# A change to a kernel

A Trainium2 kernel in Tile. Each change is traced through the code before it is run; then its result is given, and at the end why.

## The inputs

From the reference program:

~~~python
D_MODEL = 1024
BATCH = 1
SEQ = 256
DEPTH = 1
N_META = 16
D_MIX = D_MODEL
D_SC = D_MIX // 2
D_CF = D_MIX - D_SC
N_GROUPS_SC = 8
N_GROUPS_CF = 8
SC_WIDTH = 3
CF_WIDTH = 31
D_IN = 3 * D_SC + 2 * D_CF
PEER_HEADS = 8
PEER_N_KEYS = 128
PEER_N_EXPERTS = PEER_N_KEYS * PEER_N_KEYS
PEER_D_KEY = 256
PEER_D_HALF = PEER_D_KEY // 2
PEER_TOPK = 16
PEER_CHUNK = 256
EPS = 1e-6
CHUNK = 64
QBLK = 128
SB_HEADS = 8
SB_HEAD_DIM = D_MODEL // SB_HEADS
DF_HEADS = 8
DF_HEAD_DIM = D_MODEL // (2 * DF_HEADS)
SB_W = SB_HEADS * SB_HEAD_DIM
DF_QK_W = DF_HEADS * 2 * DF_HEAD_DIM
DF_V_W = DF_HEADS * 2 * DF_HEAD_DIM
IN_W = 3 * SB_W + 2 * DF_QK_W + DF_V_W
D_FF = -(-(8 * D_MODEL) // (3 * 256)) * 256
_drawn_inputs = setup_inputs
def setup_inputs(seed=0):
    out = dict(first_inputs(seed))
    for name, value in second_inputs(seed + 1).items():
        if name != "x":
            out[name + "_2"] = value
    return out
def setup_inputs(seed=0):
    import zlib
    import numpy as np
    out = dict(_drawn_inputs(seed))
    spreads = {}
    factors = {'out_norm_g_sc': 2.881,
     'b_gate_2': 2.723,
     'lam_q1_2': 3.552,
     'subln_g_2': 2.677,
     'cf_ln_g': 3.081,
     'cf_ln_b': 2.971,
     'out_norm_g_cf': 3.904,
     'norm_ffn_g': 3.926}
    for name, (base, spread) in spreads.items():
        noise = np.random.default_rng([zlib.crc32(name.encode()), seed]).standard_normal(out[name].shape)
        drawn = base * np.exp(spread * noise) if base else spread * noise
        out[name] = __import__('jax').numpy.asarray(drawn.astype(out[name].dtype))
    for name, factor in factors.items():
        out[name] = (out[name] * factor).astype(out[name].dtype)
    return out
~~~

## The kernel

This version passes the check below.

~~~python
from contextlib import ExitStack
import concourse.bass as bass
import concourse.tile as tile
from concourse import mybir
from concourse.masks import make_identity
from concourse._compat import with_exitstack
F32 = mybir.dt.float32
F32R = mybir.dt.float32r
I32 = mybir.dt.int32
U32 = mybir.dt.uint32
AF = mybir.ActivationFunctionType
ALU = mybir.AluOpType
AX = mybir.AxisListType
PSUM = bass.MemoryType.PSUM
DRAM = bass.MemoryType.DRAM
P = 128
D = 1024
NM = 16
T = 256
L = NM + T
KC = D // P
NH = 8
NK = 128
TOPK = 16
CW = 31
SCW = 3
NFF = 22
EPS = 1e-6
BIG = 1.0e30
NEG_MAX = -3.4028234663852886e38
AHEAD = 400
XN = 1
_VECS = [
    ("norm_mix_g", 8), ("norm_mix_g_2", 8), ("b_gate_2", 16),
    ("sc_conv_w", 12), ("cf_conv_w", 124), ("cf_conv_b", 4), ("cf_ln_g", 4), ("cf_ln_b", 4),
    ("out_norm_g_sc", 4), ("out_norm_g_cf", 4), ("subln_g_2", 1),
]
_OFF, _n = {}, 0
for _name, _w in _VECS:
    _OFF[_name] = _n
    _n += _w
NV = _n
@with_exitstack
def two_blocks(ctx, tc, x, feats, vecs, w_in, w_out, w_q, keys, u, v, final_g, meta2, w_in2, lams, w_gate,
               w_br_sb, w_br_df, w_out2, w_fg, w_fu, w_fd, final_g2, gains, out):
    nc = tc.nc
    const = ctx.enter_context(tc.tile_pool(name="const", bufs=1))
    wraw = ctx.enter_context(tc.tile_pool(name="wraw", bufs=5))
    whi = ctx.enter_context(tc.tile_pool(name="whi", bufs=3))
    wlo = ctx.enter_context(tc.tile_pool(name="wlo", bufs=3))
    dram = ctx.enter_context(tc.tile_pool(name="dram", bufs=1, space=DRAM))
    pacc = ctx.enter_context(tc.tile_pool(name="pacc", bufs=1, space=PSUM))
    pmm = ctx.enter_context(tc.tile_pool(name="pmm", bufs=4, space=PSUM))
    def phase(name):
        st = ExitStack()
        pool = st.enter_context(tc.tile_pool(name=name, bufs=1, reuse_waits="tile"))
        return st, pool
    def mm_tile(name):
        return pmm.tile([P, 512], F32, tag="mm", name=name)
    turn = [0]
    def at_tile(name):
        turn[0] += 1
        return pacc.tile([P, 512], F32, tag=f"a{turn[0] % 4}", name=name)
    def acc_tiles(name):
        return [pacc.tile([P, 512], F32, tag=f"a{i}", name=f"{name}{i}") for i in range(4)]
    def rows(ap, i):
        return ap[i * P:(i + 1) * P, :]
    units = []
    for c in range(4):
        units += [rows(w_in, 16 + c), rows(w_in, 12 + c)]
    for c in range(4):
        units += [rows(w_in, 8 + c), rows(w_in, c), rows(w_in, 4 + c)]
    units += [rows(w_out, c) for c in range(8)]
    ROUTE = 10
    nu = 0
    for hd in range(NH):
        units += [rows(w_q, 2 * hd), rows(w_q, 2 * hd + 1)]
        units += [rows(u, nu + j) for j in range(ROUTE)]
        nu += ROUTE
    units += [rows(u, i) for i in range(nu, NK)]
    units += [rows(v, i) for i in range(NK)]
    for base in (0, 24):
        for hd in range(NH):
            units += [rows(w_in2, base + hd), rows(w_in2, base + 8 + hd), rows(w_in2, base + 16 + hd)]
    units += [rows(w_gate, m) for m in range(16)]
    units += [rows(w_br_sb, m) for m in range(KC)]
    units += [rows(w_br_df, 0)]
    for m in range(1, KC):
        units += [rows(w_br_df, m), rows(w_out2, m - 1)]
    units += [rows(w_out2, KC - 1)]
    units += [rows(w_fg, 0), rows(w_fu, 0)]
    for m in range(1, NFF):
        units += [rows(w_fg, m), rows(w_fu, m), rows(w_fd, m - 1)]
    units += [rows(w_fd, NFF - 1)]
    loaded, ready, used = [], [], [0]
    held, latest = [], {}
    def queued(after):
        st = ExitStack()
        for i in after:
            st.enter_context(tc.issue_after(i.ins))
        return st
    def load_to(n):
        while len(loaded) < min(n, len(units)):
            i = len(loaded)
            raw = wraw.tile([P, D], F32, tag="raw", name=f"raw{i}")
            nc.sync.dma_start(raw, units[i])
            loaded.append(raw)
    def split_to(n):
        while len(ready) < min(n, len(units)):
            i = len(ready)
            with queued(held):
                hi = whi.tile([P, D], F32R, tag="hi", name=f"hi{i}")
                latest["hi"] = nc.scalar.activation(hi, loaded[i], AF.Copy)
                lo = wlo.tile([P, D], F32R, tag="lo", name=f"lo{i}")
                latest["lo"] = nc.vector.tensor_tensor(lo, loaded[i], hi.bitcast(F32), op=ALU.subtract)
            ready.append((hi, lo))
    def unit(ahead=2):
        n = used[0]
        used[0] += 1
        load_to(n + 5)
        split_to(n + 1 + ahead)
        held.clear()
        return ready[n]
    def mm_w(ps, a, cols):
        hi, lo = unit()
        ahi, alo = a
        for k in range(KC):
            ks = slice(k * P, (k + 1) * P)
            nc.tensor.matmul(ps, hi[:, ks], ahi[:, k, cols], start=(k == 0), stop=False)
            nc.tensor.matmul(ps, hi[:, ks], alo[:, k, cols], start=False, stop=False)
            nc.tensor.matmul(ps, lo[:, ks], ahi[:, k, cols], start=False, stop=(k == KC - 1))
    def mm_a(acc, ahi, alo, first, last):
        hi, lo = unit(1 if last else 2)
        for t in range(2):
            ts = slice(t * P, (t + 1) * P)
            for b in range(2):
                bs = slice(b * 512, (b + 1) * 512)
                ps = acc[2 * t + b]
                nc.tensor.matmul(ps, ahi[:, ts], hi[:, bs], start=first, stop=False)
                nc.tensor.matmul(ps, ahi[:, ts], lo[:, bs], start=False, stop=False)
                nc.tensor.matmul(ps, alo[:, ts], hi[:, bs], start=False, stop=last)
    def col(name, i):
        o = _OFF[name] + i
        return vec[:, o:o + 1]
    def sq_sum(pool, src, n, name, junk):
        ss = pool.tile([P, 2], F32, tag=f"{name}_ss", name=f"{name}_ss")
        for b in range(2):
            bs = slice(b * 512, (b + 1) * 512)
            nc.scalar.activation(junk[:n, bs], src[:n, bs], AF.Square, accum_out=ss[:n, b:b + 1])
        return ss
    def rstd(ss, n):
        nc.vector.tensor_scalar(ss[:n, 0:1], ss[:n, 0:1], 1.0 / D, EPS, op0=ALU.mult, op1=ALU.add)
        latest["root"] = nc.scalar.activation(ss[:n, 1:2], ss[:n, 1:2], AF.Sqrt, bias=ss[:n, 0:1], scale=1.0 / D)
        nc.vector.reciprocal(ss[:n, 1:2], ss[:n, 1:2])
        return ss[:, 1:2]
    def rms_rstd(pool, src, n, name, junk):
        return rstd(sq_sum(pool, src, n, name, junk), n)
    def norm_feat(xn, src, rs, g, n, dst, c0, name):
        ahi, alo = dst
        for half in range(2):
            hs = slice(half * 512, (half + 1) * 512)
            nc.vector.scalar_tensor_tensor(xn[:n, hs], src[:n, hs], rs[:n], g[:n, hs], op0=ALU.mult, op1=ALU.mult)
            ps = mm_tile(f"tr_{name}_{half}")
            for j in range(4):
                c = 4 * half + j
                nc.tensor.transpose(ps[:, j * n:(j + 1) * n], xn[:n, c * P:(c + 1) * P], ident[:n, :n])
            pj = ps[:, :4 * n].rearrange("p (a b) -> p a b", a=4)
            o = (slice(None), slice(4 * half, 4 * half + 4), slice(c0, c0 + n))
            ends = (nc.scalar.activation(ahi[o], pj, AF.Copy),
                    nc.vector.tensor_tensor(alo[o], pj, ahi[o].bitcast(F32), op=ALU.subtract))
        held[:] = ends
    def meta_tile(pool, src, name):
        m = pool.tile([P, KC, NM], F32, tag=f"{name}_m", name=f"{name}_m")
        nc.sync.dma_start(m, src)
        return m
    def meta_feat(pool, m, gname, dst, name):
        sq = pool.tile([P, KC, NM], F32, tag=f"{name}_q", name=f"{name}_q")
        nc.scalar.activation(sq, m, AF.Square)
        ps = at_tile(f"{name}_s")
        for c in range(KC):
            nc.tensor.matmul(ps[:, :NM], ones, sq[:, c, :], start=(c == 0), stop=(c == KC - 1))
        yield
        rs = pool.tile([P, NM], F32, tag=f"{name}_r", name=f"{name}_r")
        nc.scalar.activation(rs, ps[:, :NM], AF.Sqrt, bias=eps, scale=1.0 / D)
        nc.vector.reciprocal(rs, rs)
        o = _OFF[gname]
        g = vec[:, o:o + KC].unsqueeze(2).broadcast_to((P, KC, NM))
        nc.vector.tensor_tensor(m, m, rs.unsqueeze(1).broadcast_to((P, KC, NM)), op=ALU.mult)
        nc.vector.tensor_tensor(m, m, g, op=ALU.mult)
        nc.scalar.activation(dst[0], m, AF.Copy)
        nc.vector.tensor_tensor(dst[1], m, dst[0].bitcast(F32), op=ALU.subtract)
    def first():
        return tc.high_priority(offset=AHEAD)
    def table(func):
        tc.keep_in_program_order(nc.scalar.preload_act_table(func))
    def gain_row(pool, i, tag, queue):
        g = pool.tile([P, D], F32, tag=tag, name=f"gain{i}")
        queue.dma_start(g, gains[i:i + 1, :].broadcast_to((P, D)))
        return g
    ctx.enter_context(tc.manual_schedule(engines={nc.tensor.engine, nc.sync.engine}))
    s_x, px = phase("px")
    s_c, pc = phase("pc")
    nc.scalar.preload_act_table(AF.Sqrt)
    xt = [px.tile([P, D], F32, tag=f"x{t}", name=f"x{t}") for t in range(2)]
    vec = const.tile([P, NV], F32, tag="vec", name="vec")
    nc.sync.dma_start(vec, vecs)
    xf = pc.tile([P, KC, L], F32, tag="xf", name="xf")
    for c in range(0, KC, 2):
        nc.sync.dma_start(xf[:, c:c + 2, :], feats[:, c:c + 2, :])
        if c == 0:
            load_to(1)
    load_to(5)
    ones = const.tile([P, P], F32, tag="ones", name="ones")
    nc.vector.memset(ones, 1.0)
    eps = const.tile([P, 1], F32, tag="eps", name="eps")
    nc.vector.memset(eps, EPS)
    ident = const.tile([P, P], F32, tag="ident", name="ident")
    make_identity(nc, ident)
    xT = (pc.tile([P, KC, L], F32R, tag="xThi", name="xThi"), pc.tile([P, KC, L], F32R, tag="xTlo", name="xTlo"))
    junk = pc.tile([P, D], F32, tag="junk", name="junk")
    sq = pc.tile([P, KC, L], F32, tag="sq", name="sq")
    for c in range(KC):
        g = col("norm_mix_g", c)
        nc.scalar.activation(xT[0][:, c, :], xf[:, c, :], AF.Copy, scale=g)
        nc.vector.scalar_tensor_tensor(xT[1][:, c, :], xf[:, c, :], g, xT[0][:, c, :].bitcast(F32),
                                       op0=ALU.mult, op1=ALU.subtract)
        if c == 1:
            split_to(1)
        if c % 2:
            nc.scalar.activation(sq[:, c - 1:c + 1, :], xf[:, c - 1:c + 1, :], AF.Square)
    for c in range(2, KC, 2):
        nc.gpsimd.tensor_tensor(sq[:, 0:2, :], sq[:, 0:2, :], sq[:, c:c + 2, :], op=ALU.add)
    nc.gpsimd.tensor_tensor(sq[:, 0, :], sq[:, 0, :], sq[:, 1, :], op=ALU.add)
    rs1 = pc.tile([P, L], F32, tag="rs1", name="rs1")
    rs2 = pc.tile([P, L], F32, tag="rs2", name="rs2")
    def x_norm():
        ps = at_tile("x_ss")
        nc.tensor.matmul(ps[:, :L], ones, sq[:, 0, :], start=True, stop=True)
        with first():
            nc.scalar.activation(rs1, ps[:, :L], AF.Sqrt, bias=eps, scale=1.0 / D)
            nc.vector.reciprocal(rs1, rs1)
        nc.gpsimd.tensor_tensor(rs2, rs1, rs1, op=ALU.mult)
    up = pc.tile([P, 4, CW - 1 + L], F32, tag="up", name="up")
    nc.gpsimd.memset(up[:, :, :CW - 1], 0.0)
    cv = pc.tile([P, 4, SCW - 1 + L], F32, tag="cv", name="cv")
    nc.gpsimd.memset(cv[:, :, :SCW - 1], 0.0)
    bg = pc.tile([P, 4, T], F32, tag="bg", name="bg")
    inv = pc.tile([P, P], F32, tag="inv", name="inv")
    nc.gpsimd.memset(inv, 1.0 / 512)
    gd = dram.tile([NK * NK * T, 1], F32, tag="gd", name="gd")
    zero = pc.tile([P, 1024], F32, tag="zero", name="zero")
    nc.gpsimd.memset(zero, 0.0)
    gz = gd.rearrange("(i p f) o -> i p (f o)", p=P, f=1024)
    zleft = list(range(NK * NK * T // (P * 1024)))
    def zero_fill(n):
        for _ in range(min(n, len(zleft))):
            nc.sync.dma_start(gz[zleft.pop()], zero)
    def proj(name, c0=0):
        zero_fill(1 if used[0] > 2 else 0)
        ps = mm_tile(name)
        mm_w(ps[:, :L - c0], xT, slice(c0, L))
        if used[0] == XN:
            x_norm()
        if used[0] == 15:
            for t in range(2):
                nc.sync.dma_start(xt[t], x[t * P:(t + 1) * P, :])
        drip(DRIP)
        if used[0] > 2:
            more_diag(3)
        return ps
    cf = pc.tile([P, 4, T], F32, tag="cf", name="cf")
    PEC = {2: 8, 3: CW}
    DRIP = 4
    diag = {c: pc.tile([P, n, P], F32, tag=f"diag{c}", name=f"diag{c}") for c, n in PEC.items()}
    taps = []
    def conv_vector(c, k):
        src = up[:, c, NM + k:NM + k + T]
        w = col("cf_conv_w", 4 * k + c)
        if k == 0:
            nc.scalar.activation(cf[:, c, :], src, AF.Identity, bias=col("cf_conv_b", c), scale=w)
        else:
            nc.vector.scalar_tensor_tensor(cf[:, c, :], src, w, cf[:, c, :], op0=ALU.mult, op1=ALU.add)
    def drip(n):
        for c, k in taps[:n]:
            conv_vector(c, k)
        del taps[:n]
    dleft = [(c, k) for c in PEC for k in range(PEC[c])]
    def more_diag(n):
        for c, k in dleft[:n]:
            with queued([latest["hi"]]):
                nc.scalar.activation(diag[c][:, k, :], ident, AF.Copy, scale=col("cf_conv_w", 4 * k + c))
        del dleft[:n]
    def conv_tensor(c):
        ps = at_tile(f"conv{c}")
        for k in range(PEC[c]):
            nc.tensor.matmul(ps[:, :T], diag[c][:, k, :], up[:, c, NM + k:NM + k + T], start=(k == 0), stop=(k == PEC[c] - 1))
        nc.scalar.activation(cf[:, c, :], ps[:, :T], AF.Identity, bias=col("cf_conv_b", c))
    for c in range(4):
        pg = proj(f"gg{c}")
        sg = pc.tile([P, L], F32, tag="sg", name=f"sg{c}", bufs=2)
        pa = proj(f"ga{c}")
        nc.vector.tensor_tensor(sg, pg[:, :L], rs1, op=ALU.mult)
        nc.scalar.activation(sg, sg, AF.Sigmoid)
        nc.gpsimd.tensor_tensor(sg, sg, rs1, op=ALU.mult)
        nc.vector.tensor_tensor(up[:, c, CW - 1:], pa[:, :L], sg, op=ALU.mult)
        taps.extend((c, k) for k in range(PEC.get(c, 0), CW))
    ysc = pc.tile([P, 4, T], F32, tag="ysc", name="ysc")
    def short(c):
        pcg = proj(f"cg{c}")
        sc = pc.tile([P, L], F32, tag="sg", name=f"scg{c}", bufs=2)
        nc.vector.tensor_tensor(sc, pcg[:, :L], rs2, op=ALU.mult)
        pxv = proj(f"xv{c}")
        nc.vector.tensor_tensor(cv[:, c, SCW - 1:], pxv[:, :L], sc, op=ALU.mult)
        pbg = proj(f"bg{c}", NM)
        nc.vector.tensor_tensor(bg[:, c, :], pbg[:, :T], rs1[:, NM:], op=ALU.mult)
        nc.vector.tensor_scalar(ysc[:, c, :], cv[:, c, NM:NM + T], col("sc_conv_w", c), None, op0=ALU.mult)
        for k in range(1, SCW):
            nc.vector.scalar_tensor_tensor(ysc[:, c, :], cv[:, c, NM + k:NM + k + T], col("sc_conv_w", 4 * k + c),
                                           ysc[:, c, :], op0=ALU.mult, op1=ALU.add)
        nc.vector.tensor_tensor(ysc[:, c, :], ysc[:, c, :], bg[:, c, :], op=ALU.mult)
    conv_tensor(2)
    short(0)
    short(1)
    short(2)
    conv_tensor(3)
    short(3)
    drip(len(taps))
    m2T = (const.tile([P, KC, NM], F32R, tag="m2hi", name="m2hi"), const.tile([P, KC, NM], F32R, tag="m2lo", name="m2lo"))
    for _ in meta_feat(pc, meta_tile(pc, meta2, "m2"), "norm_mix_g_2", m2T, "m2"):
        pass
    csq = pc.tile([P, 4, T], F32, tag="csq", name="csq")
    def norm_mean():
        mean = at_tile("ln_mean")
        for c in range(4):
            nc.tensor.matmul(mean[:, :T], inv, cf[:, c, :], start=(c == 0), stop=(c == 3))
        for c in range(4):
            nc.vector.tensor_tensor(cf[:, c, :], cf[:, c, :], mean[:, :T], op=ALU.subtract)
            nc.scalar.activation(csq[:, c, :], cf[:, c, :], AF.Square)
    def norm_var():
        var = at_tile("ln_var")
        for c in range(4):
            nc.tensor.matmul(var[:, :T], inv, csq[:, c, :], start=(c == 0), stop=(c == 3))
        rln = pc.tile([P, T], F32, tag="rln", name="rln")
        nc.scalar.activation(rln, var[:, :T], AF.Sqrt, bias=eps)
        nc.vector.reciprocal(rln, rln)
        for c in range(4):
            nc.vector.tensor_tensor(cf[:, c, :], cf[:, c, :], rln, op=ALU.mult)
            nc.scalar.activation(cf[:, c, :], cf[:, c, :], AF.Silu, bias=col("cf_ln_b", c), scale=col("cf_ln_g", c))
    gf = gain_row(pc, 1, "gf", nc.sync)
    h = xt
    for br, (y, gname) in enumerate(((ysc, "out_norm_g_sc"), (cf, "out_norm_g_cf"))):
        ysq = pc.tile([P, 4, T], F32, tag=f"ysq{br}", name=f"ysq{br}")
        yhi = pc.tile([P, 4, T], F32R, tag=f"yhi{br}", name=f"yhi{br}")
        ylo = pc.tile([P, 4, T], F32R, tag=f"ylo{br}", name=f"ylo{br}")
        with first():
            for c in range(4):
                nc.scalar.activation(yhi[:, c, :], y[:, c, :], AF.Copy, scale=col(gname, c))
                nc.vector.scalar_tensor_tensor(ylo[:, c, :], y[:, c, :], col(gname, c), yhi[:, c, :].bitcast(F32),
                                               op0=ALU.mult, op1=ALU.subtract)
            for c in range(4):
                nc.scalar.activation(ysq[:, c, :], y[:, c, :], AF.Square)
        acc = [mm_tile(f"wo{i}") for i in range(4)] if br == 0 else acc_tiles("wo1_")
        for c in range(4):
            zero_fill(2)
            mm_a(acc, yhi[:, c], ylo[:, c], c == 0, c == 3)
            if br == 0 and c == 0:
                with first():
                    norm_mean()
            if br == 0 and c == 1:
                with first():
                    norm_var()
            if c == 2 * br:
                pss = at_tile(f"pss{br}") if br == 0 else mm_tile(f"pss{br}")
                for t in range(2):
                    for c_ in range(4):
                        nc.tensor.matmul(pss[:, t:t + 1], ysq[:, c_, t * P:(t + 1) * P], ones[:, :1],
                                         start=(c_ == 0), stop=(c_ == 3))
                rs = pc.tile([P, 2], F32, tag=f"rsb{br}", name=f"rsb{br}")
                nc.scalar.activation(rs, pss[:, :2], AF.Sqrt, bias=eps, scale=1.0 / 512)
                nc.vector.reciprocal(rs, rs)
        with first():
            for t in range(2):
                for b in range(2):
                    bs = slice(b * 512, (b + 1) * 512)
                    nc.vector.scalar_tensor_tensor(h[t][:, bs], acc[2 * t + b], rs[:, t:t + 1],
                                                   h[t][:, bs], op0=ALU.mult, op1=ALU.add)
    hsave = dram.tile([T, D], F32, tag="hsave", name="hsave")
    hT = (const.tile([P, KC, T], F32R, tag="hThi", name="hThi"), const.tile([P, KC, T], F32R, tag="hTlo", name="hTlo"))
    for t in range(2):
        hn = pc.tile([P, D], F32, tag=f"xn{t}", name=f"hn{t}")
        with first():
            rs = rms_rstd(pc, h[t], P, f"r1_{t}", junk)
            norm_feat(hn, h[t], rs, gf, P, hT, t * P, f"h{t}")
        nc.gpsimd.dma_start(hsave[t * P:(t + 1) * P, :], h[t])
    s_c.close()
    s_x.close()
    s_a, pa = phase("pa")
    act = [pa.tile([P, 4, T], F32, tag=f"act{i}", name=f"act{i}") for i in range(NK // 4)]
    s_r, pr = phase("pr")
    io16 = pr.tile([P, TOPK], F32, tag="io16", name="io16")
    nc.gpsimd.iota(io16, [[1, TOPK]], base=0, channel_multiplier=0, allow_small_or_imprecise_dtypes=True)
    tok = pr.tile([P, 2, TOPK], F32, tag="tok", name="tok")
    nc.gpsimd.iota(tok, [[P, 2], [0, TOPK]], base=0, channel_multiplier=1, allow_small_or_imprecise_dtypes=True)
    rounds = [[]]
    lam = const.tile([P, 1], F32, tag="lam", name="lam")
    sg8 = const.tile([P, 1], F32, tag="sg8", name="sg8")
    def lam_parts():
        lm = pr.tile([P, 4, 64], F32, tag="oh", name="lm")
        nc.gpsimd.dma_start(lm, lams.broadcast_to((P, 4, 64)))
        ls = pr.tile([P, 2], F32, tag="ls", name="ls")
        nc.vector.tensor_tensor(lm[:, 0:4:2], lm[:, 0:4:2], lm[:, 1:4:2], op=ALU.mult)
        nc.vector.tensor_reduce(ls, lm[:, 0:4:2], axis=AX.X, op=ALU.add)
        le = pr.tile([P, 2], F32, tag="le", name="le")
        nc.scalar.activation(le, ls, AF.Exp)
        nc.vector.scalar_tensor_tensor(lam, le[:, 0:1], 0.8 - 0.6, le[:, 1:2], op0=ALU.add, op1=ALU.subtract)
        nc.vector.tensor_scalar(sg8, col("subln_g_2", 0), 1.0 - (0.8 - 0.6), None, op0=ALU.mult)
    def route(hd):
        kt = pr.tile([P, 2, P], F32, tag="kt", name=f"kt{hd}", bufs=2)
        nc.sync.dma_start(kt, keys[:, 2 * hd:2 * hd + 2, :])
        qT = []
        for half in range(2):
            ps = mm_tile(f"q{hd}{half}")
            mm_w(ps[:, :T], hT, slice(0, T))
            q = pr.tile([P, T], F32, tag="qT", name=f"qT{hd}{half}", bufs=2)
            nc.scalar.activation(q, ps[:, :T], AF.Copy)
            qT.append(q)
        yield
        s = pr.tile([P, 2, 2, P], F32, tag="s", name=f"s{hd}", bufs=2)
        pss = mm_tile(f"sc{hd}")
        pv = pss.rearrange("p (t f n) -> p t f n", t=2, f=2)
        for t in range(2):
            for half in range(2):
                nc.tensor.matmul(pv[:, t, half, :], qT[half][:, t * P:(t + 1) * P], kt[:, half, :], start=True, stop=True)
        nc.scalar.activation(s, pv, AF.Copy)
        vv = pr.tile([P, 2, 2, TOPK], F32, tag="vv", name=f"vv{hd}", bufs=2)
        iu = pr.tile([P, 2, 2, TOPK], U32, tag="iu", name=f"iu{hd}", bufs=2)
        def top16(src, val, idx):
            nc.vector.max(val[:, 0:8], src)
            nc.vector.max_index(idx[:, 0:8], val[:, 0:8], src)
            nc.vector.match_replace(src, val[:, 0:8], src, NEG_MAX)
            nc.vector.max(val[:, 8:16], src)
            nc.vector.max_index(idx[:, 8:16], val[:, 8:16], src)
        for t in range(2):
            for half in range(2):
                top16(s[:, t, half, :], vv[:, t, half, :], iu[:, t, half, :])
            yield
        ifl = pr.tile([P, 2, 2, TOPK], F32, tag="ifl", name=f"ifl{hd}", bufs=2)
        nc.vector.tensor_copy(ifl, iu)
        cand = pr.tile([P, 2, TOPK, TOPK], F32, tag="cand", name=f"cand{hd}")
        vals = pr.tile([P, 2, TOPK], F32, tag="vals", name=f"vals{hd}", bufs=2)
        pos = pr.tile([P, 2, TOPK], U32, tag="pos", name=f"pos{hd}", bufs=2)
        for t in range(2):
            nc.vector.tensor_tensor(cand[:, t], vv[:, t, 0, :].unsqueeze(2).broadcast_to((P, TOPK, TOPK)),
                                    vv[:, t, 1, :].unsqueeze(1).broadcast_to((P, TOPK, TOPK)), op=ALU.add)
            top16(cand[:, t].rearrange("p a b -> p (a b)"), vals[:, t, :], pos[:, t, :])
            yield
        pd = pr.tile([P, 2, 2, TOPK], U32, tag="pd", name=f"pd{hd}", bufs=2)
        nc.vector.tensor_scalar(pd[:, 0], pos, 4, None, op0=ALU.logical_shift_right)
        nc.vector.tensor_scalar(pd[:, 1], pos, 15, None, op0=ALU.bitwise_and)
        pf = pr.tile([P, 2, 2, TOPK], F32, tag="pf", name=f"pf{hd}", bufs=2)
        nc.vector.tensor_copy(pf, pd)
        ef = pr.tile([P, 2, 2, TOPK], F32, tag="ef", name=f"ef{hd}", bufs=2)
        io_b = io16.unsqueeze(1).broadcast_to((P, TOPK, TOPK))
        for half in range(2):
            for t in range(2):
                oh = pr.tile([P, TOPK, TOPK], F32, tag="oh", name=f"oh{hd}{half}{t}", bufs=1)
                nc.vector.tensor_tensor(oh, pf[:, half, t, :].unsqueeze(2).broadcast_to((P, TOPK, TOPK)), io_b, op=ALU.is_equal)
                nc.vector.tensor_tensor(oh, oh, ifl[:, t, half, :].unsqueeze(1).broadcast_to((P, TOPK, TOPK)), op=ALU.mult)
                nc.vector.tensor_reduce(ef[:, half, t, :], oh, axis=AX.X, op=ALU.add)
            yield
        af = pr.tile([P, 2, TOPK], F32, tag="af", name=f"af{hd}", bufs=2)
        nc.vector.scalar_tensor_tensor(af, ef[:, 1], float(T), tok, op0=ALU.mult, op1=ALU.add)
        ai = pr.tile([P, 2, TOPK], I32, tag="ai", name=f"ai{hd}", bufs=3)
        nc.vector.scalar_tensor_tensor(ai, ef[:, 0], float(NK * T), af, op0=ALU.mult, op1=ALU.add)
        nmax = pr.tile([P, 2], F32, tag="nmax", name=f"nmax{hd}", bufs=2)
        nc.vector.tensor_scalar(nmax, vals[:, :, 0], -1.0, None, op0=ALU.mult)
        ex = pr.tile([P, 2, TOPK], F32, tag="ex", name=f"ex{hd}", bufs=2)
        sm = pr.tile([P, 2], F32, tag="sm", name=f"sm{hd}", bufs=2)
        for t in range(2):
            nc.scalar.activation(ex[:, t, :], vals[:, t, :], AF.Exp, bias=nmax[:, t:t + 1], accum_out=sm[:, t:t + 1])
        nc.vector.reciprocal(sm, sm)
        gt = pr.tile([P, 2, TOPK], F32, tag="gt", name=f"gt{hd}", bufs=3)
        nc.vector.tensor_tensor(gt, ex, sm.unsqueeze(2).broadcast_to((P, 2, TOPK)), op=ALU.mult)
        for t in range(2):
            done = []
            for s_ in range(TOPK):
                st = nc.gpsimd.indirect_dma_start(
                    out=gd[:, :], out_offset=bass.IndirectOffsetOnAxis(ap=ai[:, t, s_:s_ + 1], axis=0),
                    in_=gt[:, t, s_:s_ + 1], in_offset=None, compute_op=ALU.add)
                for o in done + rounds[-1]:
                    tc.declare_no_dep(st.ins, o.ins, reason="distinct elements")
                done.append(st)
            rounds.append(done)
    def expert_in(i):
        ps = mm_tile(f"u{i}")
        mm_w(ps[:, :T], hT, slice(0, T))
        nc.scalar.activation(act[i // 4][:, i % 4, :], ps[:, :T], AF.Copy)
    for hd in range(NH):
        steps = route(hd)
        next(steps)
        for j in range(ROUTE):
            expert_in(ROUTE * hd + j)
            next(steps, None)
    for i in range(ROUTE * NH, NK - 6):
        expert_in(i)
        if i == ROUTE * NH:
            with queued([latest["hi"], latest["lo"]]):
                lam_parts()
    s_r.close()
    s_v, pv_ = phase("pv")
    gv = gd.rearrange("(c i e t) o -> c e i (t o)", i=4, e=P, t=T)
    wts = {}
    def expert_w(i):
        c, o = divmod(i, 4)
        if o == 0:
            g4 = pv_.tile([P, 4, T], F32, tag="g4", name=f"g4_{c}", bufs=2)
            nc.gpsimd.dma_start(g4, gv[c])
            wts["g"] = g4
        sl = (slice(None), slice(o, o + 2), slice(None))
        a = act[c][sl]
        nc.scalar.activation(a, a, AF.Gelu_apprx_tanh)
        with queued([latest["lo"]]):
            nc.vector.tensor_tensor(a, a, wts["g"][sl], op=ALU.mult)
        hi = pv_.tile([P, 2, T], F32R, tag="w_hi", name=f"w_hi{i}", bufs=2)
        nc.scalar.activation(hi, a, AF.Copy)
        lo = pv_.tile([P, 2, T], F32R, tag="w_lo", name=f"w_lo{i}", bufs=2)
        nc.vector.tensor_tensor(lo, a, hi.bitcast(F32), op=ALU.subtract)
        wts[i] = hi[:, 0, :], lo[:, 0, :]
        wts[i + 1] = hi[:, 1, :], lo[:, 1, :]
    for i in range(NK - 6, NK):
        expert_in(i)
        if i == NK - 4:
            expert_w(0)
    acc = acc_tiles("v")
    for i in range(NK):
        if i % 2 == 0 and i + 2 < NK:
            expert_w(i + 2)
        mm_a(acc, *wts.pop(i), i == 0, i == NK - 1)
        if i == NK - 3:
            table(AF.Sqrt)
    s_v.close()
    s_a.close()
    s_b, pb = phase("pb")
    gb = pb.tile([P, D], F32, tag="ga", name="gb")
    nc.gpsimd.dma_start(gb, final_g.broadcast_to((P, D)))
    gm2 = gain_row(pb, 2, "gb", nc.gpsimd)
    hts = [pb.tile([P, D], F32, tag=f"ht{t}", name=f"ht{t}") for t in range(2)]
    for t in range(2):
        nc.gpsimd.dma_start(hts[t], hsave[t * P:(t + 1) * P, :])
    x2 = [pb.tile([P, D], F32, tag=f"x2{t}", name=f"x2{t}") for t in range(2)]
    junk = pb.tile([P, D], F32, tag="junk", name="junk2")
    s_q, pq = phase("pq")
    xT2 = (pq.tile([P, KC, L], F32R, tag="xT2hi", name="xT2hi"), pq.tile([P, KC, L], F32R, tag="xT2lo", name="xT2lo"))
    for i in range(2):
        nc.scalar.activation(xT2[i][:, :, :NM], m2T[i].bitcast(F32), AF.Copy)
    rss = []
    with first():
        for t in range(2):
            ht = hts[t]
            for b in range(2):
                bs = slice(b * 512, (b + 1) * 512)
                nc.vector.tensor_tensor(ht[:, bs], acc[2 * t + b], ht[:, bs], op=ALU.add)
            s1 = sq_sum(pb, ht, P, f"r2_{t}", junk)
            for b in range(2):
                bs = slice(b * 512, (b + 1) * 512)
                nc.vector.tensor_tensor(ht[:, bs], ht[:, bs], gb[:, bs], op=ALU.mult)
            s2 = sq_sum(pb, ht, P, f"r3_{t}", junk)
            v1 = pb.tile([P, 2], F32, tag=f"v1_{t}", name=f"v1_{t}")
            nc.vector.tensor_tensor(v1[:, 0:1], s1[:, 0:1], s1[:, 1:2], op=ALU.add)
            nc.vector.tensor_scalar(v1[:, 1:2], v1[:, 0:1], EPS / D, EPS * EPS, op0=ALU.mult, op1=ALU.add)
            nc.vector.scalar_tensor_tensor(s2[:, 0:1], s2[:, 0:1], 1.0 / D, v1[:, 1:2], op0=ALU.mult, op1=ALU.add)
            nc.scalar.activation(s2[:, 1:2], s2[:, 1:2], AF.Sqrt, bias=s2[:, 0:1], scale=1.0 / D)
            nc.vector.reciprocal(s2[:, 1:2], s2[:, 1:2])
            norm_feat(x2[t], ht, s2[:, 1:2], gm2, P, xT2, NM + t * P, f"x2{t}")
            rss.append(s1)
    with queued(held):
        for t in range(2):
            nc.vector.tensor_scalar(x2[t], hts[t], rstd(rss[t], P), None, op0=ALU.mult)
    gf2 = gain_row(pb, 3, "ga", nc.gpsimd)
    KT = [(0, P), (P, P), (2 * P, NM)]
    Q0 = [0, 112, 240]
    QS = slice(NM, L)
    osb = (pq.tile([P, NH, T], F32R, tag="osbhi", name="osbhi"), pq.tile([P, NH, T], F32R, tag="osblo", name="osblo"))
    odf = (pq.tile([P, NH, T], F32R, tag="odfhi", name="odfhi"), pq.tile([P, NH, T], F32R, tag="odflo", name="odflo"))
    gate = pq.tile([P, 16, T], F32, tag="gate", name="gate")
    s_sb, psb = phase("psb")
    mneg = []
    for kt, (k0, kn) in enumerate(KT):
        m = psb.tile([P, T - Q0[kt]], F32, tag=f"mneg{kt}", name=f"mneg{kt}")
        nc.gpsimd.memset(m, 0.0)
        nc.gpsimd.affine_select(m[:kn], m[:kn], [[1, T - Q0[kt]]], ALU.is_gt, -BIG, base=NM + Q0[kt] - k0,
                                channel_multiplier=-1)
        mneg.append(m)
    tri = psb.tile([P, P], F32, tag="tri", name="tri")
    nc.gpsimd.affine_select(tri, ones, [[-1, P]], ALU.is_ge, 0.0, base=0, channel_multiplier=1)
    KN = [NM + P, L]
    dist = []
    for t in range(2):
        d = psb.tile([P, KN[t]], F32, tag=f"dist{t}", name=f"dist{t}")
        nc.gpsimd.iota(d, [[1, KN[t]]], base=-(NM + t * P), channel_multiplier=-1, allow_small_or_imprecise_dtypes=True)
        dist.append(d)
    def small_parts():
        for t in range(2):
            nc.scalar.activation(dist[t], dist[t], AF.Abs)
            nc.vector.memset(dist[t][:64, NM + t * P + 64:], BIG)
    def feat(name, width, scale=1.0, tag=None, bufs=2):
        cols = QS if width == T else slice(0, L)
        ps = mm_tile(f"ps_{name}")
        mm_w(ps[:, :width], xT2, cols)
        o = psb.tile([P, width], F32, tag=tag or name, name=name, bufs=bufs)
        nc.scalar.activation(o, ps[:, :width], AF.Copy, scale=scale)
        return o
    def value(name, tag, vt):
        ps = at_tile(f"pv_{name}")
        o = psb.tile([P, 3, P], F32, tag=tag, name=name, bufs=2)
        for kt, (k0, kn) in enumerate(KT):
            nc.tensor.transpose(ps[:kn, kt * P:(kt + 1) * P], vt[:, k0:k0 + kn], ident)
        nc.scalar.activation(o[:, :2, :], ps[:, :2 * P].rearrange("p (a b) -> p a b", a=2), AF.Copy)
        nc.scalar.activation(o[:NM, 2, :], ps[:NM, 2 * P:3 * P], AF.Copy)
        return o
    def stick(hd, q, k, vT):
        zs, sps = [], []
        for kt, (k0, kn) in enumerate(KT):
            n = T - Q0[kt]
            pz = at_tile(f"z{hd}{kt}")
            nc.tensor.matmul(pz[:kn, :n], k[:, k0:k0 + kn], q[:, Q0[kt]:], start=True, stop=True)
            z = psb.tile([P, n], F32, tag=f"z{kt}", name=f"zs{hd}{kt}", bufs=2)
            nc.vector.tensor_tensor(z[:kn], pz[:kn, :n], mneg[kt][:kn], op=ALU.add)
            e = psb.tile([P, n], F32, tag=f"e{kt}", name=f"e{hd}{kt}", bufs=2)
            nc.scalar.activation(e[:kn], z[:kn], AF.Abs)
            nc.scalar.activation(e[:kn], e[:kn], AF.Exp, scale=-1.0)
            nc.scalar.activation(e[:kn], e[:kn], AF.Ln, bias=1.0)
            nc.vector.scalar_tensor_tensor(e[:kn], z[:kn], 0.0, e[:kn], op0=ALU.max, op1=ALU.add)
            zs.append(z)
            sps.append(e)
        yield
        vt = value(f"sv{hd}", "sv", vT)
        yield
        for kt, (k0, kn) in enumerate(KT):
            n = T - Q0[kt]
            ps = at_tile(f"S{hd}{kt}")
            for j in range(kt, 3):
                jn = KT[j][1]
                w = tri if j == kt else ones
                nc.tensor.matmul(ps[:kn, Q0[j] - Q0[kt]:n], w[:jn, :kn], sps[j][:jn], start=(j == kt), stop=(j == 2))
            nc.vector.tensor_tensor(zs[kt][:kn], zs[kt][:kn], ps[:kn, :n], op=ALU.subtract)
            nc.scalar.activation(zs[kt][:kn], zs[kt][:kn], AF.Exp)
        yield
        yield
        po = at_tile(f"po{hd}")
        for kt, (k0, kn) in enumerate(KT):
            nc.tensor.matmul(po[:, Q0[kt]:T], vt[:kn, kt, :], zs[kt][:kn], start=(kt == 0), stop=(kt == 2))
        nc.scalar.activation(osb[0][:, hd, :], po[:, :T], AF.Copy)
        nc.vector.tensor_tensor(osb[1][:, hd, :], po[:, :T], osb[0][:, hd, :].bitcast(F32), op=ALU.subtract)
    od = [psb.tile([P, NH, P], F32, tag=f"od{t}", name=f"od{t}") for t in range(2)]
    def diff(hd, q, k, vT):
        slope = 2.0 ** (-(hd + 1))
        ws = []
        for t in range(2):
            kn = KN[t]
            nm = psb.tile([P, 2], F32, tag="nm", name=f"nm{hd}{t}", bufs=2)
            sm = psb.tile([P, 2], F32, tag="dsm", name=f"dsm{hd}{t}", bufs=2)
            pe = []
            for c in range(2):
                cs = slice(64 * c, 64 * c + 64)
                ps = at_tile(f"ds{hd}{t}{c}")
                nc.tensor.matmul(ps[:, :kn], q[cs, t * P:(t + 1) * P], k[cs, :kn], start=True, stop=True)
                s = psb.tile([P, kn], F32, tag=f"ds{t}{c}", name=f"dss{hd}{t}{c}", bufs=2)
                nc.vector.scalar_tensor_tensor(s, dist[t], -slope, ps[:, :kn], op0=ALU.mult, op1=ALU.add)
                nc.vector.tensor_reduce(nm[:, c:c + 1], s, axis=AX.X, op=ALU.max, negate=True)
                nc.scalar.activation(s, s, AF.Exp, bias=nm[:, c:c + 1], accum_out=sm[:, c:c + 1])
                pe.append(s)
            nc.vector.reciprocal(sm, sm)
            nc.vector.tensor_scalar(pe[1], pe[1], sm[:, 1:2], lam, op0=ALU.mult, op1=ALU.mult)
            nc.vector.scalar_tensor_tensor(pe[0], pe[0], sm[:, 0:1], pe[1], op0=ALU.mult, op1=ALU.subtract)
            ws.append(pe[0])
            if t == 0:
                yield
        vt = value(f"dv{hd}", "dv", vT)
        yield
        yield
        outs = []
        for t in range(2):
            kn = KN[t]
            pw = at_tile(f"pw{hd}{t}")
            wT = psb.tile([P, 3, P], F32, tag="wT", name=f"wT{hd}{t}", bufs=2)
            tl = [(i, k0, min(n, kn - k0)) for i, (k0, n) in enumerate(KT) if k0 < kn]
            for i, k0, n in tl:
                nc.tensor.transpose(pw[:n, i * P:(i + 1) * P], ws[t][:, k0:k0 + n], ident)
            f = len(tl) - 1
            nc.scalar.activation(wT[:, :f, :], pw[:, :f * P].rearrange("p (a b) -> p a b", a=f), AF.Copy)
            nc.scalar.activation(wT[:NM, f, :], pw[:NM, f * P:(f + 1) * P], AF.Copy)
            outs.append((wT, tl))
        yield
        for t, (wT, tl) in enumerate(outs):
            po = at_tile(f"dpo{hd}{t}")
            for i, k0, n in tl:
                nc.tensor.matmul(po[:, :P], wT[:n, i, :], vt[:n, i, :], start=(i == 0), stop=(i == tl[-1][0]))
            nc.scalar.activation(od[t][:, hd, :], po[:, :P], AF.Copy)
    def diff_norm(t):
        sq = psb.tile([P, NH, P], F32, tag="osq", name=f"osq{t}")
        nc.vector.tensor_tensor(sq, od[t], od[t], op=ALU.mult)
        ss = psb.tile([P, NH], F32, tag="oss", name=f"oss{t}", bufs=2)
        nc.vector.tensor_reduce(ss, sq, axis=AX.X, op=ALU.add)
        nc.scalar.activation(ss, ss, AF.Sqrt, bias=eps, scale=1.0 / P)
        nc.vector.reciprocal(ss, ss)
        nc.vector.tensor_tensor(od[t], od[t], ss.unsqueeze(2).broadcast_to((P, NH, P)), op=ALU.mult)
        yield
        yield
        for half in range(2):
            ps = at_tile(f"dtr{t}{half}")
            for j in range(4):
                nc.tensor.transpose(ps[:, j * P:(j + 1) * P], od[t][:, 4 * half + j, :], ident)
            pr4 = ps.rearrange("p (a b) -> p a b", a=4)
            dst = (slice(None), slice(4 * half, 4 * half + 4), slice(t * P, (t + 1) * P))
            nc.scalar.activation(odf[0][dst], pr4, AF.Copy, scale=sg8)
            nc.vector.scalar_tensor_tensor(odf[1][dst], pr4, sg8, odf[0][dst].bitcast(F32), op0=ALU.mult, op1=ALU.subtract)
    running = []
    def advance():
        for g in list(running):
            if next(g, running) is running:
                running.remove(g)
    tc.keep_in_program_order(nc.scalar.preload_act_table_set("natural_log_exp_and_others"))
    for hd in range(NH):
        q = feat(f"sq{hd}", T, scale=float(P) ** -0.5, tag="sq")
        advance()
        k = feat(f"sk{hd}", L, tag="sk")
        advance()
        vT = feat(f"svT{hd}", L, tag="vT")
        running.append(stick(hd, q, k, vT))
        advance()
        if hd == 0:
            with queued([latest["hi"], latest["lo"]]):
                small_parts()
    for hd in range(NH):
        q = feat(f"dq{hd}", T, scale=0.125, tag="dq")
        advance()
        k = feat(f"dk{hd}", L, tag="dk")
        advance()
        vT = feat(f"dvT{hd}", L, tag="vT")
        running.append(diff(hd, q, k, vT))
        advance()
    for m in range(16):
        ps = mm_tile(f"g{m}")
        mm_w(ps[:, :T], xT2, QS)
        nc.scalar.activation(gate[:, m, :], ps[:, :T], AF.Identity, bias=col("b_gate_2", m))
        if m in (6, 7):
            running.append(diff_norm(m - 6))
        advance()
    assert not running
    s_sb.close()
    s_m, pm = phase("pm")
    mg = (pm.tile([P, KC, T], F32R, tag="mghi", name="mghi"), pm.tile([P, KC, T], F32R, tag="mglo", name="mglo"))
    table(AF.Sigmoid)
    for m in range(0, 16, 4):
        nc.scalar.activation(gate[:, m:m + 4, :], gate[:, m:m + 4, :], AF.Sigmoid)
    for m in range(KC):
        ps = mm_tile(f"ysb{m}")
        mm_w(ps[:, :T], osb, slice(0, T))
        nc.vector.tensor_tensor(gate[:, m, :], ps[:, :T], gate[:, m, :], op=ALU.mult)
    acc = acc_tiles("o2")
    for m in range(KC + 1):
        if m < KC:
            ps = mm_tile(f"ydf{m}")
            mm_w(ps[:, :T], odf, slice(0, T))
            nc.vector.tensor_tensor(gate[:, 8 + m, :], ps[:, :T], gate[:, 8 + m, :], op=ALU.mult)
            nc.vector.tensor_tensor(gate[:, m, :], gate[:, m, :], gate[:, 8 + m, :], op=ALU.add)
            nc.scalar.activation(mg[0][:, m, :], gate[:, m, :], AF.Copy)
            nc.vector.tensor_tensor(mg[1][:, m, :], gate[:, m, :], mg[0][:, m, :].bitcast(F32), op=ALU.subtract)
        if m > 0:
            mm_a(acc, mg[0][:, m - 1], mg[1][:, m - 1], m == 1, m == KC)
    table(AF.Sqrt)
    with first():
        for t in range(2):
            for b in range(2):
                bs = slice(b * 512, (b + 1) * 512)
                nc.vector.tensor_tensor(x2[t][:, bs], acc[2 * t + b], x2[t][:, bs], op=ALU.add)
            rs = rms_rstd(pb, x2[t], P, f"r4_{t}", junk)
            norm_feat(hts[t], x2[t], rs, gf2, P, hT, t * P, f"h2{t}")
    s_m.close()
    s_q.close()
    s_f, pf_ = phase("pf")
    gb2 = pb.tile([P, D], F32, tag="gb", name="gb2")
    nc.gpsimd.dma_start(gb2, final_g2.broadcast_to((P, D)))
    acc = acc_tiles("fd")
    prev = None
    for m in range(NFF + 1):
        cur = None
        if m < NFF:
            pg = mm_tile(f"fg{m}")
            mm_w(pg[:, :T], hT, slice(0, T))
            sl = pf_.tile([P, T], F32, tag="sl", name=f"sl{m}", bufs=2)
            nc.scalar.activation(sl, pg[:, :T], AF.Silu)
            pu = mm_tile(f"fu{m}")
            mm_w(pu[:, :T], hT, slice(0, T))
            fa = pf_.tile([P, T], F32, tag="fa", name=f"fa{m}", bufs=2)
            nc.vector.tensor_tensor(fa, pu[:, :T], sl, op=ALU.mult)
            hi = pf_.tile([P, T], F32R, tag="f_hi", name=f"f_hi{m}", bufs=2)
            nc.scalar.activation(hi, fa, AF.Copy)
            lo = pf_.tile([P, T], F32R, tag="f_lo", name=f"f_lo{m}", bufs=2)
            nc.vector.tensor_tensor(lo, fa, hi.bitcast(F32), op=ALU.subtract)
            cur = hi, lo
        if prev:
            mm_a(acc, *prev, m == 1, m == NFF)
        prev = cur
    table(AF.Sqrt)
    for t in range(2):
        for b in range(2):
            bs = slice(b * 512, (b + 1) * 512)
            nc.vector.tensor_tensor(x2[t][:, bs], acc[2 * t + b], x2[t][:, bs], op=ALU.add)
        rs = rms_rstd(pb, x2[t], P, f"r5_{t}", junk)
        o = pf_.tile([P, D], F32, tag=f"o{t}", name=f"o{t}")
        for b in range(2):
            bs = slice(b * 512, (b + 1) * 512)
            nc.vector.scalar_tensor_tensor(o[:, bs], x2[t][:, bs], rs, gb2[:, bs], op0=ALU.mult, op1=ALU.mult)
            nc.sync.dma_start(out[t * P:(t + 1) * P, bs], o[:, bs])
    s_f.close()
    s_b.close()
def _cols(w):
    k, m = w.shape
    return w.reshape(KC, P, m // P, P).transpose(2, 1, 0, 3).reshape(m, k)
def _feat(a):
    return a.reshape(-1, KC, P).transpose(2, 1, 0)
def _vec(a):
    return a.reshape(-1, P).T
def _layout(i):
    import numpy as np
    i = {k: np.asarray(a) for k, a in i.items()}
    arrays = [
        ("x", i["x"][0]),
        ("feats", _feat(np.concatenate([i["meta_tokens"], i["x"][0]], axis=0))),
        ("vecs", np.concatenate([_vec(i[n][0]) for n, _ in _VECS], axis=1)),
        ("w_in", _cols(i["w_in"][0])),
        ("w_out", i["w_out"][0]),
        ("w_q", _cols(i["peer_w_q"][0])),
        ("keys", i["peer_sub_keys"][0].reshape(2 * NH, NK, P).transpose(2, 0, 1)),
        ("u", i["peer_u"][0].reshape(NK, P, KC, P).transpose(0, 3, 2, 1).reshape(NK * P, D)),
        ("v", i["peer_v"][0]),
        ("final_g", i["final_norm_g"].reshape(1, D)),
        ("meta2", _feat(i["meta_2"])),
        ("w_in2", _cols(i["w_in_2"][0])),
        ("lams", np.concatenate([i[n] for n in ("lam_q1_2", "lam_k1_2", "lam_q2_2", "lam_k2_2")], axis=0).reshape(1, 4, 64)),
        ("w_gate", _cols(i["w_gate_2"][0])),
        ("w_br_sb", _cols(i["w_br_sb_2"][0])),
        ("w_br_df", _cols(i["w_br_df_2"][0])),
        ("w_out2", i["w_out_2"][0]),
        ("w_fg", _cols(i["w_ffn_gate_2"][0])),
        ("w_fu", _cols(i["w_ffn_up_2"][0])),
        ("w_fd", i["w_ffn_down_2"][0]),
        ("final_g2", i["norm_final_g_2"].reshape(1, D)),
        ("gains", np.concatenate([i[n] for n in ("norm_mix_g", "norm_ffn_g", "norm_mix_g_2", "norm_ffn_g_2")], axis=0)),
    ]
    return [(n, np.ascontiguousarray(a)) for n, a in arrays]
def kernel(**inputs):
    import concourse.bacc as _bacc
    import concourse.tile as _tile
    from concourse.bass_utils import run_bass_kernel_spmd as _run
    nc = _bacc.Bacc("TRN2", target_bir_lowering=False, num_devices=1)
    arrays, args = {}, []
    for name, a in _layout(inputs):
        arrays[f"in_{name}_dram"] = a
        args.append(nc.dram_tensor(f"in_{name}_dram", a.shape, mybir.dt.from_np(a.dtype), kind="ExternalInput").ap())
    args.append(nc.dram_tensor("out_0_dram", (T, D), F32, kind="ExternalOutput").ap())
    with _tile.TileContext(nc) as tc:
        two_blocks(tc, *args)
    r = _run(nc, [arrays], core_ids=[0])
    return r.results[0]["out_0_dram"].reshape(1, T, D)
~~~

## The check

Each version is built for the chip and then run in the instruction-level simulator with its race detector on. The run must end, and the outputs must be finite and agree with the reference within bounds. A version can fail by a data race, a semaphore race, a deadlock, NaN or inf, wrong values, a read of memory that it has not written, or a refusal by the build. The simulator fills memory that was never written with NaN and refuses most reads of bytes that still belong to an earlier tile. Tile gives a tile its slot at its first write; tiles of one tag take their slots in the order in which the code first writes them, while other ready work may be reordered; a deadlock over slots is found when the kernel is built. The race detector takes semaphore waits and drains, with what follows from them, as order. Queue order serves between TensorE's matmuls and transposes, except in the row-tile case below; on another engine it does not order a compute instruction's write after an earlier compute instruction's read, whatever the distance. It also counts as data races, when nothing orders them, two engines on one PSUM bank and 32-partition quadrant, reads included; two matmuls from different row tiles of one tiling mode into one bank and quadrant; and two Pool instructions in which different Q7 cores both read or both write the same 16 partitions, the cores being counted from each operand's start partition. A wait on an engine's compute instruction covers its earlier compute instructions. Most reads of SBUF or PSUM bytes last written under another tensor's name are refused, padding included.

## Change 1, to the kernel above

~~~diff
--- before.py
+++ after.py
@@ -29,7 +29,7 @@
 BIG = 1.0e30
 NEG_MAX = -3.4028234663852886e38
 AHEAD = 400
-XN = 1
+XN = 3
 _VECS = [
     ("norm_mix_g", 8), ("norm_mix_g_2", 8), ("b_gate_2", 16),
     ("sc_conv_w", 12), ("cf_conv_w", 124), ("cf_conv_b", 4), ("cf_ln_g", 4), ("cf_ln_b", 4),
@@ -270,7 +270,7 @@
         return ps
     cf = pc.tile([P, 4, T], F32, tag="cf", name="cf")
     PEC = {2: 8, 3: CW}
-    DRIP = 4
+    DRIP = 3
     diag = {c: pc.tile([P, n, P], F32, tag=f"diag{c}", name=f"diag{c}") for c, n in PEC.items()}
     taps = []
     def conv_vector(c, k):
~~~

### Trace

1. The diff, in order.
   - Hunk 1: `XN = 1` becomes `XN = 3`. It moves the call of `x_norm()` inside `proj`, and with it the first writes of `rs1` and `rs2` (pool `pc`, [128, 272] F32) and one `at_tile("x_ss")` bank.
   - Hunk 2: `DRIP = 4` becomes `DRIP = 3`. It alters how many `taps` each `proj` call emits. These read `up` and write `cf`.

2. Hunk 2: could a tap for channel 2 be emitted before `conv_tensor(2)`, which overwrites `cf[:, 2, :]`? `taps` receives 31 entries for c=0 (k from 0), 31 for c=1, 23 for c=2 (k from 8) and none for c=3. Before `conv_tensor(2)` the projections that can drip are gg1, ga1, gg2, ga2, gg3 and ga3, so 6 × 3 = 18 entries, all of channel 0. Channel 2 starts at entry 63. That order holds.

3. Are any taps lost at the lower rate? There are 85 in total. After the first 18, the four `short` calls make 12 projections, which emit 36 more, giving 54. `drip(len(taps))` emits the remaining 31 before `norm_mean` reads `cf`. The first tap is (0, 0), the `AF.Identity` form that initialises `cf[:, 0, :]`, and it comes in proj gg1, after c=0's `up` write has been traced. Each channel keeps its order, so hunk 2 alters timing only.

4. `more_diag(3)` is governed by `used[0] > 2`, not by either constant. Before `conv_tensor(2)`, six calls give 18 diagonals against the 8 required. Before `conv_tensor(3)`, fifteen calls cover all 39. These operands are complete.

5. Hunk 1: at which call does `if used[0] == XN: x_norm()` fire? `mm_w` calls `unit()`, which raises `used[0]` by one per projection, and no `unit()` call precedes the first `proj`. So gg0 leaves it at 1, ga0 at 2, gg1 at 3. Formerly `x_norm()` was traced inside gg0; now it is traced inside gg1, in the second trip of `for c in range(4)`.

6. What reads `rs1` before that? Trip c=0 runs `pg = proj("gg0")`, `pa = proj("ga0")`, and then
   `nc.vector.tensor_tensor(sg, pg[:, :L], rs1, op=ALU.mult)` and, after the sigmoid,
   `nc.gpsimd.tensor_tensor(sg, sg, rs1, op=ALU.mult)`.
   Both come with `used[0]` at 2. Had XN been 2, the norm would have fallen inside ga0, ahead of both lines. At 3 it does not.

7. Does any other line write `rs1` earlier? `rs1 = pc.tile(...)` only names it. The sole writes are in `x_norm`: `nc.scalar.activation(rs1, ps[:, :L], AF.Sqrt, ...)` and `nc.vector.reciprocal(rs1, rs1)`. No memset or DMA touches it.

8. Could `with first():` (offset 400) lift those writes ahead of the reads? Dependencies follow traced accesses: the reads come first in the code, so the later write is write-after-read against them. Priority chooses among ready instructions and cannot turn a later write into the producer of an earlier read. The reads therefore have no producer on any schedule.

9. What do the reads meet? `rs1` gets its slot at its first write, which lies behind the reads. If an address is given at all, its 272 words per partition have never been written under that name, and the simulator holds NaN there or refuses the bytes. The value would go into `sg`, then `up[:, 0, CW-1:]`, then `cf[:, 0]`. A builder stop over a tile without a slot is conceivable, but the printed lines do not show one.

10. Remaining places: `rs2` is first read in `short(0)`, after gg3, so its later write still precedes that read. `sq[:, 0, :]` is complete before gg0. From c=1 on, the `rs1` reads follow the gg1 write. `at_tile("x_ss")` is still the first rotation of `turn`, since no other `at_tile` occurs before `conv_tensor(2)`, so bank assignment is unchanged.

11. Weighing: hunk 2 closes by count. Hunk 1 leaves two c=0 reads of `rs1` with no earlier write, certain on every schedule, ahead of any output comparison. The forecast is a failure as a read of never-written memory; NaN on the way or a build-time stop over the unplaced tile are the lesser alternatives.

Verdict before the run: it reads memory that it has not written, or goes out of bounds (chance of passing: 2 in 100).

### Result

The version read memory that it had not written, or went out of bounds.

~~~text
RuntimeError: Attempt to read data for sbuf tensor rs1_144 (id: 24) accessed memory that's uninitialized
~~~

## Trying a fix

Steps 5 to 7 and 9 found this fault. The tensor `rs1_144` (id 24) in the message is the `rs1` tile, which the c=0 gate lines read while `XN = 3` leaves `x_norm()` to gg1. A repair has to supply its write before those lines.

~~~diff
--- before.py
+++ after.py
@@ -30,5 +30,5 @@
 NEG_MAX = -3.4028234663852886e38
 AHEAD = 400
-XN = 3
+XN = 2
 _VECS = [
     ("norm_mix_g", 8), ("norm_mix_g_2", 8), ("b_gate_2", 16),
~~~

With `XN = 2` the norm is traced inside ga0, after its matmuls and before both c=0 reads of `rs1`. It still comes one projection later than originally, and `DRIP = 3` stays. No `at_tile` call comes between, so the bank rotation is the same, and gg0 and ga0 hold two of four `mm` slots. `rs2` and the tap counts stay in order. What remains is a fault that the early stop hid, which seems unlikely. Chance of passing: 95 in 100.

The patched version passed the check.

The run confirms that `XN = 2` with `DRIP = 3` passes; the patched version was not run on a chip. The patch cures the fault, since `rs1` is written in ga0 before both reads. It gives up one of the two projections by which the change delayed `x_norm()`. Keeping `XN = 3` would mean moving the c=0 gate lines behind gg1, which was not tried. Neither hunk was tested alone.

## Why change 1 failed

The deciding rule comes from the code and the message: a tile must be written before the first traced line that reads it, because a later write can only follow the read. Before the change `XN = 1` put the norm in gg0, ahead of both c=0 gate lines.

A chip would be harmed too (not run): the code would scale channel 0's gate by whatever the bytes hold and carry it through `up` and `cf` to the output.

The trace in hindsight. The forecast was right. Steps 6 and 7 decided it, and step 8 rightly ruled out help from `first()`.

The counts hold on recounting: 31 + 31 + 23 = 85 taps, 18 + 36 = 54 dripped, 31 left, and 15 × 3 = 45 diagonals against 39 needed.

Step 9 left open NaN on the way or a stop by the builder over the unplaced tile. The message settles it: the read itself was refused. Step 6 also foresaw that 2 would be early enough, which the pass of the patched version bears out.

To carry over. When a counter constant decides in which call a tile's only write is traced, count the calls made before the first line that reads that tile, and check that the write falls in one of them.
